# A change to a kernel

A Trainium2 kernel in Tile for eight cores. Each change is traced through the code before it is run; then its result is given, and at the end why.

## The inputs

From the reference program:

~~~python
D_MODEL = 2048
BATCH = 1
SEQ = 256
DEPTH = 1
CHUNK = 128
A_GROUPS = 8
A_WIDTH = 1024
A_GROUP_DIM = A_WIDTH // A_GROUPS
B_HEADS = 8
B_HEAD_DIM = 128
B_WIDTH = B_HEADS * B_HEAD_DIM
Q_BLOCK = 128
N_EXPERTS = 32
TOP_K = 4
D_EXPERT = 512
SWIGLU_LIMIT = 7.0
SWIGLU_ALPHA = 1.702
DEEPNORM_ALPHA = (2.0 * DEPTH) ** 0.25
DEEPNORM_BETA = (8.0 * DEPTH) ** -0.25
LN_EPS = 1e-5
NEG_INF = -1e30
IN_SPLITS = (A_WIDTH, 2 * A_WIDTH, 2 * A_WIDTH + B_WIDTH, 2 * A_WIDTH + 2 * B_WIDTH,
             2 * A_WIDTH + 3 * B_WIDTH, 2 * A_WIDTH + 3 * B_WIDTH + B_HEADS,
             2 * A_WIDTH + 3 * B_WIDTH + B_HEADS + D_MODEL)
IN_COLS = 2 * A_WIDTH + 3 * B_WIDTH + B_HEADS + 2 * D_MODEL
kernel_name = "hybrid_sgu_fox_moe_deepnorm_adaln"
_drawn_inputs = setup_float32
def setup_float32(seed: int = 0) -> dict:
    key = jax.random.key(0)
    ks = jax.random.split(key, 24)
    L, D, E, F = DEPTH, D_MODEL, N_EXPERTS, D_EXPERT
    def nrm(k, shape, scale):
        return jax.random.normal(k, shape, jnp.float32) * scale
    tril = jnp.tril(jnp.ones((CHUNK, CHUNK), jnp.float32))
    return {
        "x": nrm(ks[0], (BATCH, SEQ, D), 1.0),
        "c": nrm(ks[1], (BATCH, D), 1.0),
        "w_ada": nrm(ks[2], (L, D, 6 * D), 0.1 * D ** -0.5),
        "b_ada": nrm(ks[3], (L, 6 * D), 0.02),
        "w_in": nrm(ks[4], (L, D, IN_COLS), D ** -0.5),
        "b_f": 2.0 + nrm(ks[5], (L, B_HEADS), 0.5),
        "sgu_ln_g": 1.0 + nrm(ks[6], (L, A_GROUPS, A_GROUP_DIM), 0.02),
        "spatial_w": tril * nrm(ks[7], (L, A_GROUPS, CHUNK, CHUNK), CHUNK ** -0.5),
        "spatial_b": 1.0 + nrm(ks[8], (L, A_GROUPS, CHUNK), 0.02),
        "w_proj_a": nrm(ks[9], (L, A_WIDTH, D), A_WIDTH ** -0.5),
        "w_proj_b": nrm(ks[10], (L, B_WIDTH, D), B_WIDTH ** -0.5),
        "w_o": nrm(ks[11], (L, D, D), DEEPNORM_BETA * D ** -0.5),
        "ln1_g": 1.0 + nrm(ks[12], (L, D), 0.02),
        "ln1_b": nrm(ks[13], (L, D), 0.02),
        "router_w": nrm(ks[14], (L, D, E), D ** -0.5),
        "router_b": nrm(ks[15], (L, E), 0.01),
        "w_gate": nrm(ks[16], (L, E, D, F), D ** -0.5),
        "b_gate": nrm(ks[17], (L, E, F), 0.02),
        "w_up": nrm(ks[18], (L, E, D, F), D ** -0.5),
        "b_up": nrm(ks[19], (L, E, F), 0.02),
        "w_down": nrm(ks[20], (L, E, F, D), DEEPNORM_BETA * F ** -0.5),
        "b_down": nrm(ks[21], (L, E, D), 0.02),
        "ln2_g": 1.0 + nrm(ks[22], (L, D), 0.02),
        "ln2_b": nrm(ks[23], (L, D), 0.02),
    }
def setup_float32(seed=0):
    import zlib
    import numpy as np
    out = dict(_drawn_inputs(seed))
    spreads = {}
    factors = {'sgu_ln_g': 5.105,
     'spatial_b': 7.315,
     'router_b': 2.717,
     'b_gate': 8.0,
     'b_up': 8.0,
     'b_down': 6.401,
     'ln2_g': 2.831,
     'ln2_b': 2.879}
    for name, (base, spread) in spreads.items():
        noise = np.random.default_rng([zlib.crc32(name.encode()), seed]).standard_normal(out[name].shape)
        drawn = base * np.exp(spread * noise) if base else spread * noise
        out[name] = __import__('jax').numpy.asarray(drawn.astype(out[name].dtype))
    for name, factor in factors.items():
        out[name] = (out[name] * factor).astype(out[name].dtype)
    return out
def setup_inputs():
    return {k: jnp.asarray(v).astype(jnp.bfloat16) for k, v in setup_float32(0).items()}
~~~

## The kernel

This version passes the check below. Parts that the changes do not touch are left out, as marked.

~~~python
import contextlib
from concourse import mybir
import concourse.bass as bass
AX = ("core_a", "core_b", "hbm")
BF = mybir.dt.bfloat16
F32 = mybir.dt.float32
ALU = mybir.AluOpType
ACT = mybir.ActivationFunctionType
XAX = mybir.AxisListType.X
GROUPS = [list(range(8))]
ALPHA = 2.0 ** 0.25
EPS = 1e-5
C = 128
def input_shard_spec():
    return {
        "b_f": (None, AX),
        "sgu_ln_g": (None, AX, None),
        "spatial_w": (None, AX, None, None),
        "spatial_b": (None, AX, None),
        "w_proj_a": (None, None, AX),
        "w_proj_b": (None, None, AX),
        "w_o": (None, None, AX),
# ... lines 23 to 30 left out
def kernel(tc, ins, outs):
    nc = tc.nc
    V, A, G, T = nc.vector, nc.scalar, nc.gpsimd, nc.tensor
    out = outs[0]
    pid_sp = nc.sync.partition_id()
    pid_v = nc.vector.partition_id()
    hist = []
    depth_now = [3]
    def load(dst, src, depth=None):
        depth = depth or depth_now[0]
        i = nc.sync.dma_start(out=dst, in_=src)
        if len(hist) >= depth:
            tc.add_manual_dep(
                i.ins, hist[-depth].ins.name,
                mybir.DependencyInfo(mybir.DependencyClass.Sync, mybir.DependencyReason.DATA),
                reason="keep the DMA queue shallow")
        hist.append(i)
        return i
    def small(dst, src):
        nc.sync.dma_start(out=dst, in_=src)
    with contextlib.ExitStack() as es:
        wp = es.enter_context(tc.sbuf_pool(name="wts", bufs=14))
        mp = es.enter_context(tc.sbuf_pool(name="mid", bufs=5))
        sp0 = es.enter_context(tc.sbuf_pool(name="one", bufs=1))
        pp = es.enter_context(tc.psum_pool(name="ps", bufs=8))
        es.enter_context(tc.manual_schedule(engines={mybir.EngineType.PE}))
        shared = {"t2": 4, "t1": 8, "o": 2, "keep": 1, "lnv": 1}
# ... lines 58 to 66 left out
        class sp:
            @staticmethod
            def tile(shape, dt, name):
                tag = tags.get(name)
                if tag:
                    return sp0.tile(shape, dt, name=name, tag=tag, bufs=shared[tag])
                return sp0.tile(shape, dt, name=name)
        def bank(dt=F32):
            return pp.tile([128, 512 if dt == F32 else 1024], dt, name="bank", tag="bank")
        def wtile(shape, name):
            return wp.tile(shape, BF, name=name, tag="w")
        def mtile(shape, name):
            return mp.tile(shape, BF, name=name, tag="m")
        def ada_src(j):
            return ins["w_ada"][0, :, bass.ds(pid_sp * 256 + j * 2048, 256)].rearrange("(k p) f -> p k f", p=128)
        def win_src(col, n):
            return ins["w_in"][0, :, bass.ds(col, n)].rearrange("(k p) f -> p k f", p=128)
        def parts(dst, src, n=16, p=4):
            for i in range(p):
                load(dst[:, i * n // p:(i + 1) * n // p], src[:, i * n // p:(i + 1) * n // p])
        vecc = sp.tile([16, 128], BF, name="vecc")
        small(vecc[:], ins["c"][0, :].rearrange("(k p) -> k p", p=128))
        x = mtile([128, 2, 2048], "x")
        for tt in range(2):
            for h in range(2):
                load(x[:, tt, h * 1024:(h + 1) * 1024], ins["x"][0, tt * 128:(tt + 1) * 128, h * 1024:(h + 1) * 1024])
        bada = sp.tile([6, 256], BF, name="bada")
        small(bada[:], ins["b_ada"][0, :].rearrange("(j r) -> j r", j=6)[:, bass.ds(pid_sp * 256, 256)])
        ada = [None] * 6
        def load_ada(j):
            ada[j] = wtile([128, 16, 256], "ada%d" % j)
            parts(ada[j], ada_src(j))
        load_ada(0)
        load_ada(1)
        wg = []
        def load_g(ab):
            wg.append(wtile([128, 16, 256], "wg%d" % ab))
            parts(wg[ab], win_src(pid_sp * 256 + (5128, 7176)[ab], 256))
# ... lines 105 to 108 left out
        bft = sp.tile([128, 1], BF, name="bft")
# ... lines 110 to 115 left out
        sw = sp.tile([128, 128], BF, name="sw")
        small(sw[:], ins["spatial_w"][0, 0])
        sb = sp.tile([128, 128], BF, name="sb")
        small(sb[:], ins["spatial_b"][0, 0].partition_broadcast(128))
        parts(wau[:, 1], win_src(pid_sp * 128, 128), p=2)
        vecs = sp.tile([65, 128], BF, name="vecs")
# ... lines 122 to 130 left out
        rw = sp.tile([128, 2, 32], BF, name="rw")
        small(rw[:], ins["router_w"][0].rearrange("(m p) e -> p m e", p=128))
        rb = sp.tile([128, 32], BF, name="rb")
# ... lines 134 to 138 left out
        bd = sp.tile([128, 512], BF, name="bd")
        for n in range(4):
            small(bd[32 * n:32 * n + 4, :], ins["b_down"][0, :, n * 512:(n + 1) * 512])
        def load_lnv(which):
            t = sp.tile([128, 2, 512], BF, name="lnv")
            for i, nm in enumerate((which + "_g", which + "_b")):
                for c4 in range(4):
                    small(t[32 * c4:32 * c4 + 32, i, :], ins[nm][0, c4 * 512:(c4 + 1) * 512].partition_broadcast(32))
            return t
        lnv1 = load_lnv("ln1")
        xT = mtile([128, 16, 256], "xT")
        yabf = mtile([128, 2, 8, 256], "yabf")
        mg = mtile([128, 2, 8, 256], "mg")
        yf = mtile([128, 2, 8, 2, 128], "yf")
        modf = sp.tile([128, 8, 2, 2], F32, name="modf")
        ABf = sp.tile([128, 8, 4], F32, name="ABf")
        abf = sp.tile([128, 8, 64], F32, name="abf")
        g2c = sp.tile([128, 8, 2], F32, name="g2c")
        lpf = sp.tile([128, 8, 70], F32, name="lpf")
        ident2 = sp.tile([128, 2, 256], BF, name="ident2")
        V.memset(ident2[:], 0.0)
        for tt in range(2):
            G.affine_select(out=ident2[:, tt, :], in_=ident2[:, tt, :], pattern=[[-1, 256]],
                            compare_op=ALU.not_equal, fill=1.0, base=tt * 128, channel_multiplier=1)
        ident = ident2[:, 0, 0:128]
        onesf = sp.tile([128, 128], F32, name="onesf")
        V.memset(onesf[:], 1.0)
        onesb = sp.tile([128, 128], BF, name="onesb")
        V.memset(onesb[:], 1.0)
        first = es.enter_context(contextlib.ExitStack())
        cc = first.enter_context(tc.collective(
            replica_groups=GROUPS, shared_outs=[modf[:], yabf[:], mg[:], yf[:], ABf[:], abf[:], lpf[:]], sems=9))
        s1, s2a, s2b, s3a, s3b, s1b, s4a, s4b, s4c = cc.sems
        U = sp.tile([128, 128], F32, name="U")
        G.affine_select(out=U[:], in_=onesf[:], pattern=[[1, 128]], compare_op=ALU.is_ge, fill=0.0,
                        base=0, channel_multiplier=-1)
        Ub = sp.tile([128, 128], BF, name="Ub")
        G.affine_select(out=Ub[:], in_=onesb[:], pattern=[[1, 128]], compare_op=ALU.is_ge, fill=0.0,
                        base=0, channel_multiplier=-1)
        Us = sp.tile([128, 128], BF, name="Us")
        G.affine_select(out=Us[:], in_=onesb[:], pattern=[[1, 128]], compare_op=ALU.is_gt, fill=0.0,
                        base=0, channel_multiplier=-1)
        Mneg = sp.tile([128, 128], BF, name="Mneg")
        V.memset(Mneg[:], 0.0)
        G.affine_select(out=Mneg[:], in_=Mneg[:], pattern=[[-1, 128]], compare_op=ALU.is_ge, fill=-1e30,
                        base=0, channel_multiplier=1)
        iof = sp.tile([128, C], F32, name="iof")
        G.iota(iof[:], pattern=[[1, C]], base=0, channel_multiplier=0, allow_small_or_imprecise_dtypes=True)
        nhalf = sp.tile([128, 2], F32, name="nhalf")
        V.memset(nhalf[:], -0.5)
        def rsqrt(dst, v, n):
            V.tensor_scalar(dst, v, EPS, None, ALU.add)
            G.tensor_tensor(dst, dst, nhalf[:, 0:n], ALU.pow)
        pv = bank(BF)
        T.transpose(pv[:, 0:16], vecc[:], ident[0:16, 0:16])
        cT_ = sp.tile([128, 16], F32, name="cT_")
        V.tensor_copy(cT_[:], pv[:, 0:16])
        th = sp.tile([128, 16], F32, name="th")
        A.activation(th[:], cT_[:], ACT.Tanh, scale=0.5)
        c2 = sp.tile([128, 16], F32, name="c2")
        V.tensor_scalar(c2[:], cT_[:], 0.5, None, ALU.mult)
        cond = sp.tile([128, 16], BF, name="cond")
# ... lines 201 to 212 left out
        bTt = sp.tile([128, 12], F32, name="bTt")
        V.tensor_copy(bTt[:], pvb[:, 0:12])
        bT = bTt[:].rearrange("p (m j) -> p j m", m=2)
        def mod_cols(pm, c, j):
            for m in range(2):
                for k in range(16):
                    T.matmul(pm[:, 2 * c + m:2 * c + m + 1], lhsT=ada[j][:, k, m * 128:(m + 1) * 128],
                             rhs=cond[:, k:k + 1], start=(k == 0), stop=(k == 15))
# ... lines 221 to 223 left out
        mod = sp.tile([128, 2, 2], F32, name="mod")
        V.tensor_tensor(mod[:, 0, :], pm[:, 0:2], bT[:, 0, :], ALU.add)
        V.scalar_tensor_tensor(mod[:, 1, :], pm[:, 2:4], 1.0, bT[:, 1, :], ALU.add, ALU.add)
        inc = cc.remote_dma_broadcast_einops(
            modf[:].rearrange("p r j m -> p r (j m)"), mod[:].rearrange("p j m -> p (j m)"),
            remote_sem=s1, repeat="R p f -> S p R f")
        cc.wait_inc(s1, inc, acquire=[modf[:]])
        hT = mtile([128, 16, 256], "hT")
        for k in range(16):
# ... lines 233 to 237 left out
        axo = sp.tile([128, 2, 256], F32, name="axo")
        vg = sp.tile([128, 2, 128], F32, name="vg")
        vb = sp.tile([128, 2, 128], BF, name="vb")
        fx = sp.tile([128, 2], F32, name="fx")
        def ztok(w, n):
            pz = bank()
            for tt in range(2):
                for k in range(16):
                    T.matmul(pz[:, tt * n:(tt + 1) * n], lhsT=hT[:, k, tt * 128:(tt + 1) * 128], rhs=w[:, k, :],
                             start=(k == 0), stop=(k == 15))
            return pz[:, 0:2 * n].rearrange("p (a f) -> p a f", a=2)
        def zT(w, cols, pz=None, off=0):
            pz = pz or bank()
            for i in range(off, off + cols // 128):
                for k in range(16):
                    T.matmul(pz[:, i * 256:(i + 1) * 256], lhsT=w[:, k, i * 128:(i + 1) * 128], rhs=hT[:, k, :],
                             start=(k == 0), stop=(k == 15))
            return pz
        qT = sp.tile([128, 256], BF, name="qT")
        kT = sp.tile([128, 256], BF, name="kT")
        uT = sp.tile([128, 256], F32, name="uT")
# ... lines 259 to 262 left out
        nab = sp.tile([128, 2], F32, name="nab")
        V.scalar_tensor_tensor(nab[:], fx[:], -1.0, fx[:], ALU.mult, ALU.min)
        en = sp.tile([128, 2], F32, name="en")
        A.activation(en[:], nab[:], ACT.Exp)
        ln = sp.tile([128, 2], F32, name="ln")
        A.activation(ln[:], en[:], ACT.Ln, bias=1.0)
        mn = sp.tile([128, 2], F32, name="mn")
        V.tensor_scalar(mn[:], fx[:], 0.0, None, ALU.min)
        nlf = sp.tile([128, 2], F32, name="nlf")
        V.tensor_tensor(nlf[:], ln[:], mn[:], ALU.subtract)
        nlb = sp.tile([128, 2, 128], F32, name="nlb")
        for tt in range(2):
# ... lines 275 to 289 left out
        P = sp.tile([128, 3, 128], BF, name="P")
        for qb, (pb, n) in enumerate(((ps, 128), (ps1, 256))):
            nmx = sp.tile([128, 1], F32, name="nmx%d" % qb)
            V.tensor_reduce(nmx[:], pb[:, 0:n], XAX, ALU.max, negate=True)
            pe = sp.tile([128, 256], F32, name="pe%d" % qb)
            sm = sp.tile([128, 1], F32, name="sm%d" % qb)
            A.activation(pe[:, 0:n], pb[:, 0:n], ACT.Exp, bias=nmx[:], accum_out=sm[:])
            ri = sp.tile([128, 1], F32, name="ri%d" % qb)
            V.reciprocal(ri[:], sm[:])
            V.tensor_scalar(P[:, qb:2 * qb + 1, :].rearrange("p a t -> p (a t)"), pe[:, 0:n], ri[:], None, ALU.mult)
        gate = sp.tile([128, 2, 2, 256], F32, name="gate")
        def gates(ab, pz):
            th2 = sp.tile([128, 512], F32, name="th2")
            A.activation(th2[:], pz[:], ACT.Tanh, scale=0.5)
            V.tensor_scalar(gate[:, ab].rearrange("p m t -> p (m t)"), th2[:], 0.5, 0.5, ALU.mult, ALU.add)
# ... lines 305 to 308 left out
        vT = sp.tile([128, 65], F32, name="vT")
        V.tensor_copy(vT[:], pv[:, 0:65])
        yab = sp.tile([128, 2, 256], BF, name="yab")
        vn = sp.tile([128, 2, 128], BF, name="vn")
        for tt in range(2):
            st = sp.tile([128, 6], F32, name="st%d" % tt)
            V.bn_stats(st[:], vg[:, tt, :])
            mv = sp.tile([128, 2], F32, name="mv%d" % tt)
            V.bn_aggr(mv[:], st[:])
            rs = sp.tile([128, 1], F32, name="rs%d" % tt)
# ... lines 319 to 322 left out
        wT = sp.tile([128, 128], BF, name="wT")
# ... lines 324 to 327 left out
        PT = sp.tile([128, 3, 128], BF, name="PT")
# ... lines 329 to 336 left out
        inc = cc.remote_dma_broadcast_einops(yabf[:, 1], yab[:, 1], remote_sem=s2b, repeat="R p f -> S p R f")
        cc.wait_inc(s2b, inc, acquire=[yabf[:, 1]])
        pgb = zT(wg[1], 128)
        pmix = bank()
        for tt in range(2):
            T.matmul(pmix[:, tt * 128:(tt + 1) * 128], lhsT=vn[:, tt, :], rhs=wT[:], start=True, stop=True)
        ymix = sp.tile([128, 2, 128], F32, name="ymix")
        for tt in range(2):
            V.scalar_tensor_tensor(ymix[:, tt, :], pmix[:, tt * 128:(tt + 1) * 128], vT[:, 64:65], sb[:], ALU.mult, ALU.add)
        V.tensor_tensor(yab[:, 0, :], ymix[:].rearrange("p a t -> p (a t)"), uT[:], ALU.mult)
        inc = cc.remote_dma_broadcast_einops(yabf[:, 0], yab[:, 0], remote_sem=s2a, repeat="R p f -> S p R f")
        cc.wait_inc(s2a, inc, acquire=[yabf[:, 0]])
        gates(0, pga)
        gates(1, zT(wg[1], 128, pgb, 1))
        V.tensor_scalar(axo[:], xT[:, bass.ds(pid_v * 2, 2), :], ALPHA, None, ALU.mult)
        mo = sp.tile([128, 2, 256], BF, name="mo")
        pps = [bank() for m in range(2)]
        def proj(ab, m):
            for g in range(8):
                T.matmul(pps[m][:, ab * 256:(ab + 1) * 256], lhsT=wpr[:, ab, g, m * 128:(m + 1) * 128],
                         rhs=yabf[:, ab, g, :], start=(g == 0), stop=(g == 7))
        proj(1, 0)
        proj(1, 1)
        for m in range(2):
            proj(0, m)
            t1 = sp.tile([128, 2, 256], F32, name="t1")
            V.tensor_tensor(t1[:], pps[m][:].rearrange("p (a t) -> p a t", a=2), gate[:, :, m, :], ALU.mult)
            V.tensor_tensor(mo[:, m, :], t1[:, 0, :], t1[:, 1, :], ALU.add)
            inc = cc.remote_dma_broadcast_einops(mg[:, m], mo[:, m, :], remote_sem=(s3a, s3b)[m], repeat="R p f -> S p R f")
            cc.wait_inc((s3a, s3b)[m], inc, acquire=[mg[:, m]])
        yT = sp.tile([128, 2, 256], F32, name="yT")
        lp = sp.tile([128, 2, 35], F32, name="lp")
        yb = sp.tile([128, 2, 256], BF, name="yb")
        yo = sp.tile([128, 2, 2, 128], BF, name="yo")
        pmo = [bank() for m in range(2)]
        pm2 = bank()
        lno = sp.tile([128, 2, 2], F32, name="lno")
        V.tensor_copy(lno[:], vT[:, 0:32].rearrange("p (a k) -> p a k", a=2)[:, :, bass.ds(pid_v * 2, 2)])
        def mix(m, mk):
            for r in range(8):
                T.matmul(pmo[m][:, 0:256], lhsT=wo[:, 2 * r + mk, m * 128:(m + 1) * 128], rhs=mg[:, mk, r, :],
                         start=(mk == 0 and r == 0), stop=(mk == 1 and r == 7))
        def evac(m):
            V.scalar_tensor_tensor(yT[:, m, :], pmo[m][:, 0:256], g1[:, m:m + 1], axo[:, m, :], ALU.mult, ALU.add)
            V.tensor_copy(yb[:, m, :], yT[:, m, :])
        def send_y(m):
            pyt = bank(BF)
            for tt in range(2):
                T.transpose(pyt[:, tt * 128:(tt + 1) * 128], yb[:, m, tt * 128:(tt + 1) * 128], ident)
            V.tensor_copy(yo[:, m].rearrange("p a t -> p (a t)"), pyt[:, 0:256])
            for tt in range(2):
                sq = sp.tile([128, 128], BF, name="sq%d%d" % (m, tt))
                A.activation(sq[:], pyt[:, tt * 128:(tt + 1) * 128], ACT.Square, accum_out=lp[:, tt, 33 + m:34 + m])
            sem = (s4b, s4c)[m]
            i = cc.remote_dma_broadcast_einops(yf[:, m].rearrange("p r a j -> p r (a j)"), yo[:, m].rearrange("p a t -> p (a t)"),
                                               remote_sem=sem, repeat="R p f -> S p R f")
            cc.wait_inc(sem, i, acquire=[yf[:, m]])
        mix(0, 0)
        mix(1, 0)
# ... lines 396 to 398 left out
        g1 = sp.tile([128, 2], F32, name="g1")
# ... lines 400 to 404 left out
        sc2 = sp.tile([128, 2], F32, name="sc2")
        V.scalar_tensor_tensor(sc2[:], pm2[:, 4:6], 1.0, bT[:, 4, :], ALU.add, ALU.add)
        AB = sp.tile([128, 2, 2], F32, name="AB")
        V.tensor_tensor(AB[:], lno[:], sc2[:].unsqueeze(1).to_broadcast([128, 2, 2]), ALU.mult)
        abrw = sp.tile([128, 2, 2, 32], F32, name="abrw")
        arw = sp.tile([128, 2, 33], F32, name="arw")
# ... lines 411 to 415 left out
        for tt in range(2):
# ... lines 417 to 420 left out
        i1 = cc.remote_dma_broadcast_einops(lpf[:], lp[:].rearrange("p a f -> p (a f)"), remote_sem=s4a, repeat="R p f -> S p R f")
        cc.wait_inc(s4a, i1, acquire=[lpf[:]])
        mod_cols(pm2, 1, 3)
        V.tensor_tensor(AB[:, 1, :], AB[:, 1, :], pm2[:, 2:4], ALU.add)
# ... lines 425 to 428 left out
        pab = bank()
        for m in range(2):
            T.matmul(pab[:, 0:64], lhsT=onesf[:], rhs=abrw[:, m].rearrange("p a e -> p (a e)"), start=(m == 0), stop=(m == 1))
        abp = sp.tile([128, 64], F32, name="abp")
        V.tensor_copy(abp[:], pab[:, 0:64])
        inc = cc.remote_dma_broadcast_einops(abf[:], abp[:], remote_sem=s1b, repeat="R p f -> S p R f")
        inc += cc.remote_dma_broadcast_einops(ABf[:], AB[:].rearrange("p a m -> p (a m)"),
                                              remote_sem=s1b, repeat="R p f -> S p R f")
        cc.wait_inc(s1b, inc, acquire=[ABf[:], abf[:]])
        first.close()
        wgt, wut, wdt = {}, {}, {}
        for e in range(4):
            depth_now[0] = 3 if e == 0 else 6
            for nm, d in (("w_gate", wgt), ("w_up", wut)):
                src = ins[nm][0, e].rearrange("(k p) f -> p k f", p=128)
                d[e] = []
# ... lines 445 to 450 left out
            for h in range(2):
                t = wtile([128, 2, 4, 512], "w_down%d%d" % (e, h))
                for j in range(2):
                    n = 2 * h + j
                    parts(t[:, j], src[:, :, n * 512:(n + 1) * 512], 4, 2)
                wdt[e].append(t)
        tot = sp.tile([128, 2, 35], F32, name="tot")
        V.tensor_reduce(tot[:].rearrange("p a f -> p (a f)"), lpf[:].rearrange("p r f -> p f r"), XAX, ALU.add)
        mu = sp.tile([128, 2], F32, name="mu")
        V.tensor_scalar(mu[:], tot[:, :, 32], 1.0 / 2048, None, ALU.mult)
        nmu = sp.tile([128, 2], F32, name="nmu")
        V.tensor_scalar(nmu[:], tot[:, :, 32], -1.0 / 2048, None, ALU.mult)
        m2 = sp.tile([128, 2], F32, name="m2")
        V.tensor_tensor(m2[:], mu[:], mu[:], ALU.mult)
        var = sp.tile([128, 2], F32, name="var")
        V.scalar_tensor_tensor(var[:], tot[:, :, 33], 1.0 / 2048, m2[:], ALU.mult, ALU.subtract)
        V.scalar_tensor_tensor(var[:], tot[:, :, 34], 1.0 / 2048, var[:], ALU.mult, ALU.add)
        rstd = sp.tile([128, 2], F32, name="rstd")
        rsqrt(rstd[:], var[:], 2)
        yn = mtile([128, 2, 2048], "yn")
        for tt in range(2):
            V.tensor_scalar(yn[:, tt, :].rearrange("p (r m j) -> p m r j", r=8, m=2), yf[:, :, :, tt, :],
                            mu[:, tt:tt + 1], rstd[:, tt:tt + 1], ALU.subtract, ALU.mult)
        abs_ = sp.tile([128, 64], F32, name="abs")
        V.tensor_reduce(abs_[:], abf[:].rearrange("p r f -> p f r"), XAX, ALU.add)
        V.tensor_tensor(abs_[:, 32:64], abs_[:, 32:64], rb[:], ALU.add)
        lg = sp.tile([128, 2, 36], F32, name="lg")
        V.memset(lg[:], 3e38)
        t8 = sp.tile([128, 2, 8], F32, name="t8")
        rep = sp.tile([128, 2, 36], F32, name="rep")
        nm8 = sp.tile([128, 2], F32, name="nm8")
        ex = sp.tile([128, 2, 32], F32, name="ex")
        msk = sp.tile([128, 2, 32], F32, name="msk")
        sme = sp.tile([128, 2], F32, name="sme")
        cmb = sp.tile([128, 2, 32], F32, name="cmb")
        lt = sp.tile([128, 2, 32], F32, name="lt")
        for tt in range(2):
# ... lines 488 to 492 left out
        for tt in range(2):
            V.match_replace(rep[:, tt, :], t8[:, tt, :], lg[:, tt, :], -3e38)
            A.activation(ex[:, tt, :], lg[:, tt, 0:32], ACT.Exp, bias=nm8[:, tt:tt + 1])
        V.tensor_tensor(msk[:], rep[:, :, 0:32], lg[:, :, 0:32], ALU.not_equal)
        for tt in range(2):
            V.scalar_tensor_tensor(cmb[:, tt, :], ex[:, tt, :], 1.0, msk[:, tt, :], ALU.mult, ALU.mult,
                                   accum_out=sme[:, tt:tt + 1])
        rse = sp.tile([128, 2], F32, name="rse")
        V.reciprocal(rse[:], sme[:])
        cl = sp.tile([128, 2, 4], F32, name="cl")
        ml = sp.tile([128, 2, 4], F32, name="ml")
        V.tensor_copy(ml[:], msk[:, :, bass.ds(pid_v * 4, 4)])
        V.tensor_copy(cl[:], cmb[:, :, bass.ds(pid_v * 4, 4)])
        for tt in range(2):
            V.tensor_scalar(cl[:, tt, :], cl[:, tt, :], rse[:, tt:tt + 1], None, ALU.mult)
        mlb = sp.tile([128, 2, 4], BF, name="mlb")
        V.tensor_copy(mlb[:], ml[:])
        ppos = bank()
        T.matmul(ppos[:, 0:4], lhsT=Us[:], rhs=mlb[:, 0, :], start=True, stop=True)
        T.matmul(ppos[:, 4:8], lhsT=onesb[:], rhs=mlb[:, 0, :], start=True, stop=False)
        T.matmul(ppos[:, 4:8], lhsT=Us[:], rhs=mlb[:, 1, :], start=False, stop=True)
        pos = sp.tile([128, 2, 4], F32, name="pos")
        V.scalar_tensor_tensor(pos[:], ppos[:, 0:8].rearrange("p (a e) -> p a e", a=2), 1.0, ml[:], ALU.add, ALU.mult)
        V.tensor_scalar(pos[:], pos[:], -1.0, None, ALU.add)
        S = sp.tile([128, 8, C], BF, name="S")
        for tt in range(2):
            V.tensor_tensor(S[:, 4 * tt:4 * tt + 4, :], iof[:].unsqueeze(1).to_broadcast([128, 4, C]),
                            pos[:, tt, :].unsqueeze(2).to_broadcast([128, 4, C]), ALU.is_equal)
        xg = [mtile([128, 8, 4 * C], "xg%d" % h) for h in range(2)]
        for k in range(16):
            pg = bank()
# ... lines 524 to 533 left out
        bu1 = sp.tile([128, 4, 4], F32, name="bu1")
        V.tensor_scalar(bu1[:], bgu[:, 1], 1.0, None, ALU.add)
        def gate_half(e):
            gg = sp.tile([128, 4, C], F32, name="gg")
            tg = sp.tile([128, 4, C], F32, name="tg")
            for ft in range(4):
                pgu = bank()
                for k in range(16):
                    T.matmul(pgu[:, 0:C], lhsT=wgt[e][k // 8][:, k % 8, ft * 128:(ft + 1) * 128],
                             rhs=xg[k // 8][:, k % 8, e * C:(e + 1) * C], start=(k == 0), stop=(k == 15))
                V.tensor_scalar(gg[:, ft, :], pgu[:, 0:C], bgu[:, 0, e, ft:ft + 1], 7.0, ALU.add, ALU.min)
            for h in range(2):
                g_, t_ = (t[:, 2 * h:2 * h + 2, :].rearrange("p f s -> p (f s)") for t in (gg, tg))
                A.activation(t_, g_, ACT.Tanh, scale=0.851)
                V.scalar_tensor_tensor(t_, t_, 1.0, g_, ALU.add, ALU.mult)
            return tg
        def up_half(e, tg):
            uu = sp.tile([128, 4, C], F32, name="uu")
            act = sp.tile([128, 4, C], BF, name="act")
            for ft in range(4):
                pgu = bank()
                for k in range(16):
                    T.matmul(pgu[:, 0:C], lhsT=wut[e][k // 8][:, k % 8, ft * 128:(ft + 1) * 128],
                             rhs=xg[k // 8][:, k % 8, e * C:(e + 1) * C], start=(k == 0), stop=(k == 15))
                V.tensor_scalar(uu[:, ft, :], pgu[:, 0:C], bu1[:, e, ft:ft + 1], 8.0, ALU.add, ALU.min)
                V.scalar_tensor_tensor(act[:, ft, :], uu[:, ft, :], -6.0, tg[:, ft, :], ALU.max, ALU.mult)
            return act
        def down(act, wd, n):
            pd = bank()
            for ft in range(4):
                T.matmul(pd[:], lhsT=act[:, ft, :], rhs=wd[n // 2][:, n % 2, ft, :], start=(ft == 0), stop=(ft == 3))
            return pd
        def combine(e, o_ap, n, t2):
            pc = bank()
            b_ap = base[:, t2, n * 512:(n + 1) * 512]
            if e == 0:
                rows = slice(32 * n, 32 * n + 4)
                T.matmul(pc[:], lhsT=cT[rows, t2, :], rhs=bd[rows, :], start=True, stop=False, tile_position=(32 * n, 0))
            T.matmul(pc[:], lhsT=WT[:, e, t2, :], rhs=o_ap, start=(e > 0), stop=True)
            if e == 0:
                A.copy(b_ap, pc[:])
            else:
                V.tensor_tensor(b_ap, pc[:], b_ap, ALU.add)
        rv = mtile([128, 8, 512], "rv")
        fin = mtile([128, 2, 8, 256], "fin")
        base = mtile([128, 2, 2048], "base")
        cc = es.enter_context(tc.collective(replica_groups=GROUPS, shared_outs=[rv[:], fin[:], g2c[:]], sems=7))
        mod_cols(pm2, 3, 5)
        g2o = sp.tile([128, 2], F32, name="g2o")
        V.scalar_tensor_tensor(g2o[:], pm2[:, 6:8], 1.0, bT[:, 5, :], ALU.add, ALU.add)
        inc = cc.remote_dma_broadcast_einops(g2c[:], g2o[:], remote_sem=cc.sems[6], repeat="R p f -> S p R f")
        cc.wait_inc(cc.sems[6], inc, acquire=[g2c[:]])
        act = up_half(0, gate_half(0))
        SC = sp.tile([128, 8, C], BF, name="SC")
        clh = sp.tile([128, 8], F32, name="clh")
# ... lines 589 to 594 left out
        WT = sp.tile([128, 4, 2, 128], BF, name="WT")
        for t2 in range(2):
            V.tensor_copy(WT[:, :, t2, :].rearrange("p e (s a) -> p e s a", a=16),
                          pwt[:].rearrange("p (e s t a) -> p t e s a", e=4, t=2, a=16)[:, t2])
        clb = sp.tile([128, 2, 4, 32], BF, name="clb")
# ... lines 600 to 603 left out
        for tt in range(2):
            T.transpose(pct[:, tt * 128:(tt + 1) * 128], clb[:, tt].rearrange("p n e -> p (n e)"), ident)
        cT = sp.tile([128, 2, 128], BF, name="cT")
        for t2 in range(2):
            V.tensor_copy(cT[:, t2, :].rearrange("p (s a) -> p s a", a=16),
                          pct[:, 0:256].rearrange("p (s t a) -> p t s a", t=2, a=16)[:, t2])
        sel = sp.tile([128, 2, 32], BF, name="sel")
        V.tensor_copy(sel[:], ident2[:, :, bass.ds(pid_v * 32, 32)])
        px1 = bank()
        for c4 in range(4):
# ... lines 614 to 616 left out
        x1a = sp.tile([128, 512], F32, name="x1a")
# ... lines 618 to 620 left out
        lnv2 = load_lnv("ln2")
        g32 = sp.tile([128, 32], F32, name="g32")
        V.tensor_reduce(g32[:], ident.rearrange("p (c j) -> p j c", c=4), XAX, ALU.add)
        G4 = sp.tile([128, 128], F32, name="G4")
        V.tensor_scalar(G4[:].rearrange("p (c j) -> p c j", c=4), g32[:].unsqueeze(1).to_broadcast([128, 4, 32]),
                        0.25, None, ALU.mult)
        g2d = sp0.tile([128, 16, 128], BF, name="g2d", tag="o", bufs=shared["o"])
        V.tensor_tensor(g2d[:], ident.unsqueeze(1).to_broadcast([128, 16, 128]),
                        g2c[:].rearrange("p r m -> p (r m)").unsqueeze(2).to_broadcast([128, 16, 128]), ALU.mult)
        g2v = sp.tile([128, 2048], BF, name="g2v")
# ... lines 631 to 638 left out
        for e in range(4):
            if e > 0:
                tg = gate_half(e)
# ... lines 642 to 645 left out
            if e < 3:
                prev = sp.tile([128, 2048], BF, name="o")
# ... lines 648 to 650 left out
        o3s = {}
        def last_down(n):
            pd = down(act, wdt[3], n)
            o3s[n] = sp.tile([128, 512], BF, name="o3")
            V.tensor_tensor(o3s[n][:], pd[:], g2v[:, n * 512:(n + 1) * 512], ALU.mult)
        def last_combine(n):
            cols = slice(n * 512, (n + 1) * 512)
            snd = sp0.tile([128, 2, 512], BF, name="snd", tag="t2", bufs=shared["t2"])
            for t2 in range(2):
                pc = bank()
                T.matmul(pc[:], lhsT=ident, rhs=base[:, t2, cols], start=True, stop=False)
                T.matmul(pc[:], lhsT=WT[:, 3, t2, :], rhs=o3s[n][:], start=False, stop=True)
                (V.tensor_copy if t2 else A.copy)(snd[:, t2, :], pc[:])
            inc = cc.remote_dma_broadcast_einops(
                rv[32 * n:32 * n + 32], snd[:], remote_sem=cc.sems[n],
                rearrange="R (S a) T f -> S (T a) R f", sizes={"a": 16})
            cc.wait_inc(cc.sems[n], inc, acquire=[rv[32 * n:32 * n + 32]])
        def last_sum(n):
            for r in range(8):
                T.matmul(pf[32 * n:32 * n + 32, :], lhsT=ident[32 * n:32 * n + 32, 32 * n:32 * n + 32],
                         rhs=rv[32 * n:32 * n + 32, r, :], start=(r == 0), stop=(r == 7),
                         tile_position=(32 * n, 32 * n))
        pf = bank()
        last_down(0)
# ... lines 675 to 680 left out
        last_combine(3)
        for n in range(4):
            last_sum(n)
        y2 = sp.tile([128, 512], F32, name="y2")
        V.tensor_tensor(y2[:], pf[:], x1a[:], ALU.add)
        st2 = sp.tile([128, 6], F32, name="st2")
        V.bn_stats(st2[:], y2[:])
        mv2 = sp.tile([128, 2], F32, name="mv2")
        V.bn_aggr(mv2[:], st2[:])
        V.scalar_tensor_tensor(mv2[:, 1:2], mv2[:, 0:1], mv2[:, 0:1], mv2[:, 1:2], ALU.mult, ALU.add)
        pst = bank()
        T.matmul(pst[:, 0:2], lhsT=G4[:], rhs=mv2[:], start=True, stop=True)
        ms = sp.tile([128, 2], F32, name="ms")
        V.tensor_copy(ms[:], pst[:, 0:2])
        v2 = sp.tile([128, 1], F32, name="v2")
        V.scalar_tensor_tensor(v2[:], ms[:, 0:1], ms[:, 0:1], ms[:, 1:2], ALU.mult, ALU.subtract)
        r2 = sp.tile([128, 1], F32, name="r2")
        V.tensor_scalar(v2[:], v2[:], -1.0, EPS, ALU.mult, ALU.add)
        G.tensor_tensor(r2[:], v2[:], nhalf[:, 0:1], ALU.pow)
        V.scalar_tensor_tensor(y2[:], y2[:], ms[:, 0:1], lnv2[:, 0, :], ALU.subtract, ALU.mult)
        fo = sp.tile([128, 2, 256], BF, name="fo")
        for h in range(2):
            V.scalar_tensor_tensor(fo[:, h], y2[:, h * 256:(h + 1) * 256], r2[:], lnv2[:, 1, h * 256:(h + 1) * 256],
                                   ALU.mult, ALU.add)
            inc = cc.remote_dma_broadcast_einops(fin[:, h], fo[:, h], remote_sem=cc.sems[4 + h], repeat="R p f -> S p R f")
            cc.wait_inc(cc.sems[4 + h], inc, acquire=[fin[:, h]])
# ... lines 707 to 712 left out
~~~

## The check

Each version is built for the chip and then run in the instruction-level simulator with its race detector on. The run must end, and the outputs must be finite and agree with the reference within bounds. A version can fail by a data race, a semaphore race, a deadlock, NaN or inf, wrong values, a read of memory that it has not written, or a refusal by the build. The simulator fills memory that was never written with NaN and refuses most reads of bytes that still belong to an earlier tile. Tile gives a tile its slot at its first write; tiles of one tag take their slots in the order in which the code first writes them, while other ready work may be reordered; a deadlock over slots is found when the kernel is built.

## Change 1, to the kernel above

~~~diff
--- before.py
+++ after.py
@@ -142,8 +142,7 @@
         def load_lnv(which):
             t = sp.tile([128, 2, 512], BF, name="lnv")
             for i, nm in enumerate((which + "_g", which + "_b")):
-                for c4 in range(4):
-                    small(t[32 * c4:32 * c4 + 32, i, :], ins[nm][0, c4 * 512:(c4 + 1) * 512].partition_broadcast(32))
+                small(t[:, i, :], ins[nm][0, :].rearrange("(c f) -> c f", c=4).unsqueeze(1).to_broadcast([4, 32, 512]))
             return t
         lnv1 = load_lnv("ln1")
         xT = mtile([128, 16, 256], "xT")
@@ -183,7 +182,10 @@
         G.affine_select(out=Mneg[:], in_=Mneg[:], pattern=[[-1, 128]], compare_op=ALU.is_ge, fill=-1e30,
                         base=0, channel_multiplier=1)
         iof = sp.tile([128, C], F32, name="iof")
-        G.iota(iof[:], pattern=[[1, C]], base=0, channel_multiplier=0, allow_small_or_imprecise_dtypes=True)
+        G.iota(iof[:], pattern=[[1, C]], base=1, channel_multiplier=0, allow_small_or_imprecise_dtypes=True)
+        epsr = sp.tile([1, 3], F32, name="epsr")
+        V.memset(epsr[:], 0.0)
+        V.memset(epsr[:, 1:2], EPS)
         nhalf = sp.tile([128, 2], F32, name="nhalf")
         V.memset(nhalf[:], -0.5)
         def rsqrt(dst, v, n):
@@ -430,7 +432,7 @@
         for m in range(2):
             T.matmul(pab[:, 0:64], lhsT=onesf[:], rhs=abrw[:, m].rearrange("p a e -> p (a e)"), start=(m == 0), stop=(m == 1))
         abp = sp.tile([128, 64], F32, name="abp")
-        V.tensor_copy(abp[:], pab[:, 0:64])
+        A.copy(abp[:], pab[:, 0:64])
         inc = cc.remote_dma_broadcast_einops(abf[:], abp[:], remote_sem=s1b, repeat="R p f -> S p R f")
         inc += cc.remote_dma_broadcast_einops(ABf[:], AB[:].rearrange("p a m -> p (a m)"),
                                               remote_sem=s1b, repeat="R p f -> S p R f")
@@ -438,7 +440,7 @@
         first.close()
         wgt, wut, wdt = {}, {}, {}
         for e in range(4):
-            depth_now[0] = 3 if e == 0 else 6
+            depth_now[0] = 4 if e == 0 else 6
             for nm, d in (("w_gate", wgt), ("w_up", wut)):
                 src = ins[nm][0, e].rearrange("(k p) f -> p k f", p=128)
                 d[e] = []
@@ -452,7 +454,11 @@
                 t = wtile([128, 2, 4, 512], "w_down%d%d" % (e, h))
                 for j in range(2):
                     n = 2 * h + j
-                    parts(t[:, j], src[:, :, n * 512:(n + 1) * 512], 4, 2)
+                    if (e, n) == (3, 3):
+                        for c0 in (0, 256):
+                            load(t[:, j, :, c0:c0 + 256], src[:, :, n * 512 + c0:n * 512 + c0 + 256])
+                    else:
+                        parts(t[:, j], src[:, :, n * 512:(n + 1) * 512], 4, 2)
                 wdt[e].append(t)
         tot = sp.tile([128, 2, 35], F32, name="tot")
         V.tensor_reduce(tot[:].rearrange("p a f -> p (a f)"), lpf[:].rearrange("p r f -> p f r"), XAX, ALU.add)
@@ -468,9 +474,13 @@
         rstd = sp.tile([128, 2], F32, name="rstd")
         rsqrt(rstd[:], var[:], 2)
         yn = mtile([128, 2, 2048], "yn")
-        for tt in range(2):
-            V.tensor_scalar(yn[:, tt, :].rearrange("p (r m j) -> p m r j", r=8, m=2), yf[:, :, :, tt, :],
-                            mu[:, tt:tt + 1], rstd[:, tt:tt + 1], ALU.subtract, ALU.mult)
+        nmr = sp.tile([128, 1], F32, name="nmr")
+        V.tensor_tensor(nmr[:], nmu[:, 1:2], rstd[:, 1:2], ALU.mult)
+        def ynv(tt):
+            return yn[:, tt, :].rearrange("p (r m j) -> p m r j", r=8, m=2), yf[:, :, :, tt, :]
+        V.tensor_scalar(*ynv(0), mu[:, 0:1], rstd[:, 0:1], ALU.subtract, ALU.mult)
+        for m in range(2):
+            A.activation(ynv(1)[0][:, m], ynv(1)[1][:, m], ACT.Identity, bias=nmr[:], scale=rstd[:, 1:2])
         abs_ = sp.tile([128, 64], F32, name="abs")
         V.tensor_reduce(abs_[:], abf[:].rearrange("p r f -> p f r"), XAX, ALU.add)
         V.tensor_tensor(abs_[:, 32:64], abs_[:, 32:64], rb[:], ALU.add)
@@ -494,30 +504,27 @@
             V.match_replace(rep[:, tt, :], t8[:, tt, :], lg[:, tt, :], -3e38)
             A.activation(ex[:, tt, :], lg[:, tt, 0:32], ACT.Exp, bias=nm8[:, tt:tt + 1])
         V.tensor_tensor(msk[:], rep[:, :, 0:32], lg[:, :, 0:32], ALU.not_equal)
+        mlb = sp.tile([128, 2, 4], BF, name="mlb")
+        V.tensor_copy(mlb[:], msk[:, :, bass.ds(pid_v * 4, 4)])
+        ppos = bank()
+        T.matmul(ppos[:, 0:4], lhsT=Us[:], rhs=mlb[:, 0, :], start=True, stop=True)
+        T.matmul(ppos[:, 4:8], lhsT=onesb[:], rhs=mlb[:, 0, :], start=True, stop=False)
+        T.matmul(ppos[:, 4:8], lhsT=Us[:], rhs=mlb[:, 1, :], start=False, stop=True)
+        pos = sp.tile([128, 2, 4], F32, name="pos")
+        V.scalar_tensor_tensor(pos[:], ppos[:, 0:8].rearrange("p (a e) -> p a e", a=2), 1.0, mlb[:], ALU.add, ALU.mult)
+        S = sp.tile([128, 8, C], BF, name="S")
+        for tt in range(2):
+            V.tensor_tensor(S[:, 4 * tt:4 * tt + 4, :], iof[:].unsqueeze(1).to_broadcast([128, 4, C]),
+                            pos[:, tt, :].unsqueeze(2).to_broadcast([128, 4, C]), ALU.is_equal)
         for tt in range(2):
             V.scalar_tensor_tensor(cmb[:, tt, :], ex[:, tt, :], 1.0, msk[:, tt, :], ALU.mult, ALU.mult,
                                    accum_out=sme[:, tt:tt + 1])
         rse = sp.tile([128, 2], F32, name="rse")
         V.reciprocal(rse[:], sme[:])
         cl = sp.tile([128, 2, 4], F32, name="cl")
-        ml = sp.tile([128, 2, 4], F32, name="ml")
-        V.tensor_copy(ml[:], msk[:, :, bass.ds(pid_v * 4, 4)])
         V.tensor_copy(cl[:], cmb[:, :, bass.ds(pid_v * 4, 4)])
         for tt in range(2):
             V.tensor_scalar(cl[:, tt, :], cl[:, tt, :], rse[:, tt:tt + 1], None, ALU.mult)
-        mlb = sp.tile([128, 2, 4], BF, name="mlb")
-        V.tensor_copy(mlb[:], ml[:])
-        ppos = bank()
-        T.matmul(ppos[:, 0:4], lhsT=Us[:], rhs=mlb[:, 0, :], start=True, stop=True)
-        T.matmul(ppos[:, 4:8], lhsT=onesb[:], rhs=mlb[:, 0, :], start=True, stop=False)
-        T.matmul(ppos[:, 4:8], lhsT=Us[:], rhs=mlb[:, 1, :], start=False, stop=True)
-        pos = sp.tile([128, 2, 4], F32, name="pos")
-        V.scalar_tensor_tensor(pos[:], ppos[:, 0:8].rearrange("p (a e) -> p a e", a=2), 1.0, ml[:], ALU.add, ALU.mult)
-        V.tensor_scalar(pos[:], pos[:], -1.0, None, ALU.add)
-        S = sp.tile([128, 8, C], BF, name="S")
-        for tt in range(2):
-            V.tensor_tensor(S[:, 4 * tt:4 * tt + 4, :], iof[:].unsqueeze(1).to_broadcast([128, 4, C]),
-                            pos[:, tt, :].unsqueeze(2).to_broadcast([128, 4, C]), ALU.is_equal)
         xg = [mtile([128, 8, 4 * C], "xg%d" % h) for h in range(2)]
         for k in range(16):
             pg = bank()
@@ -574,16 +581,20 @@
                 A.copy(b_ap, pc[:])
             else:
                 V.tensor_tensor(b_ap, pc[:], b_ap, ALU.add)
-        rv = mtile([128, 8, 512], "rv")
+        rv = mtile([128, 4096], "rv")
         fin = mtile([128, 2, 8, 256], "fin")
         base = mtile([128, 2, 2048], "base")
-        cc = es.enter_context(tc.collective(replica_groups=GROUPS, shared_outs=[rv[:], fin[:], g2c[:]], sems=7))
+        cc = es.enter_context(tc.collective(replica_groups=GROUPS, shared_outs=[rv[:], fin[:], g2c[:]], sems=8))
         mod_cols(pm2, 3, 5)
         g2o = sp.tile([128, 2], F32, name="g2o")
         V.scalar_tensor_tensor(g2o[:], pm2[:, 6:8], 1.0, bT[:, 5, :], ALU.add, ALU.add)
-        inc = cc.remote_dma_broadcast_einops(g2c[:], g2o[:], remote_sem=cc.sems[6], repeat="R p f -> S p R f")
-        cc.wait_inc(cc.sems[6], inc, acquire=[g2c[:]])
+        inc = cc.remote_dma_broadcast_einops(g2c[:], g2o[:], remote_sem=cc.sems[7], repeat="R p f -> S p R f")
+        cc.wait_inc(cc.sems[7], inc, acquire=[g2c[:]])
+        g2d = sp0.tile([128, 16, 128], BF, name="g2d", tag="o", bufs=shared["o"])
+        G.tensor_tensor(g2d[:], ident.unsqueeze(1).to_broadcast([128, 16, 128]),
+                        g2c[:].rearrange("p r m -> p (r m)").unsqueeze(2).to_broadcast([128, 16, 128]), ALU.mult)
         act = up_half(0, gate_half(0))
+        tg1 = gate_half(1)
         SC = sp.tile([128, 8, C], BF, name="SC")
         clh = sp.tile([128, 8], F32, name="clh")
         V.tensor_scalar(clh[:], cl[:].rearrange("p a e -> p (a e)"), 0.5, None, ALU.mult)
@@ -624,9 +635,6 @@
         G4 = sp.tile([128, 128], F32, name="G4")
         V.tensor_scalar(G4[:].rearrange("p (c j) -> p c j", c=4), g32[:].unsqueeze(1).to_broadcast([128, 4, 32]),
                         0.25, None, ALU.mult)
-        g2d = sp0.tile([128, 16, 128], BF, name="g2d", tag="o", bufs=shared["o"])
-        V.tensor_tensor(g2d[:], ident.unsqueeze(1).to_broadcast([128, 16, 128]),
-                        g2c[:].rearrange("p r m -> p (r m)").unsqueeze(2).to_broadcast([128, 16, 128]), ALU.mult)
         g2v = sp.tile([128, 2048], BF, name="g2v")
         for n in range(4):
             pg2 = bank()
@@ -638,7 +646,7 @@
         prev = None
         for e in range(4):
             if e > 0:
-                tg = gate_half(e)
+                tg = tg1 if e == 1 else gate_half(e)
                 for n in range(4):
                     for t2 in range(2):
                         combine(e - 1, prev[:, n * 512:(n + 1) * 512], n, t2)
@@ -648,29 +656,45 @@
                 for n in range(4):
                     pd = down(act, wdt[e], n)
                     V.tensor_tensor(prev[:, n * 512:(n + 1) * 512], pd[:], g2v[:, n * 512:(n + 1) * 512], ALU.mult)
+        ra = sp.tile([128, 16], F32, name="ra")
+        V.tensor_reduce(ra[:], ident.rearrange("p (r a) -> p a r", r=8), XAX, ALU.add)
+        rsel = sp.tile([128, 2, 32], BF, name="rsel")
+        V.memset(rsel[:], 0.0)
+        for t2 in range(2):
+            V.tensor_copy(rsel[:, t2, 16 * t2:16 * t2 + 16], ra[:])
+        chunks = ((0, 512), (512, 512), (1024, 512), (1536, 256), (1792, 256))
         o3s = {}
-        def last_down(n):
-            pd = down(act, wdt[3], n)
-            o3s[n] = sp.tile([128, 512], BF, name="o3")
-            V.tensor_tensor(o3s[n][:], pd[:], g2v[:, n * 512:(n + 1) * 512], ALU.mult)
-        def last_combine(n):
-            cols = slice(n * 512, (n + 1) * 512)
-            snd = sp0.tile([128, 2, 512], BF, name="snd", tag="t2", bufs=shared["t2"])
+        def last_down(c):
+            c0, w = chunks[c]
+            pd = bank()
+            for ft in range(4):
+                T.matmul(pd[:, 0:w], lhsT=act[:, ft, :], rhs=wdt[3][c0 // 1024][:, c0 // 512 % 2, ft, c0 % 512:c0 % 512 + w],
+                         start=(ft == 0), stop=(ft == 3))
+            o3s[c] = sp.tile([128, 512], BF, name="o3")
+            V.tensor_tensor(o3s[c][:, 0:w], pd[:, 0:w], g2v[:, c0:c0 + w], ALU.mult)
+        def last_combine(c):
+            c0, w = chunks[c]
+            snd = sp0.tile([128, 2, w], BF, name="snd", tag="t2", bufs=shared["t2"])
             for t2 in range(2):
                 pc = bank()
-                T.matmul(pc[:], lhsT=ident, rhs=base[:, t2, cols], start=True, stop=False)
-                T.matmul(pc[:], lhsT=WT[:, 3, t2, :], rhs=o3s[n][:], start=False, stop=True)
-                (V.tensor_copy if t2 else A.copy)(snd[:, t2, :], pc[:])
-            inc = cc.remote_dma_broadcast_einops(
-                rv[32 * n:32 * n + 32], snd[:], remote_sem=cc.sems[n],
-                rearrange="R (S a) T f -> S (T a) R f", sizes={"a": 16})
-            cc.wait_inc(cc.sems[n], inc, acquire=[rv[32 * n:32 * n + 32]])
-        def last_sum(n):
-            for r in range(8):
-                T.matmul(pf[32 * n:32 * n + 32, :], lhsT=ident[32 * n:32 * n + 32, 32 * n:32 * n + 32],
-                         rhs=rv[32 * n:32 * n + 32, r, :], start=(r == 0), stop=(r == 7),
-                         tile_position=(32 * n, 32 * n))
+                T.matmul(pc[:, 0:w], lhsT=ident, rhs=base[:, t2, c0:c0 + w], start=True, stop=False)
+                T.matmul(pc[:, 0:w], lhsT=WT[:, 3, t2, :], rhs=o3s[c][:, 0:w], start=False, stop=True)
+                (V.tensor_copy if t2 else A.copy)(snd[:, t2, :], pc[:, 0:w])
+            dst = rv[:, 2 * c0:2 * c0 + 2 * w].rearrange("p (t f) -> p t f", t=2)
+            inc = cc.remote_dma_broadcast_einops(dst, snd[:], remote_sem=cc.sems[c],
+                                                 rearrange="R (S a) T f -> S (R a) T f", sizes={"a": 16})
+            cc.wait_inc(cc.sems[c], inc, acquire=[dst])
+        def last_sum(c):
+            c0, w = chunks[c]
+            n = c0 // 512
+            for f0 in range(0, w, 256):
+                dst = (pf, pf2)[(c0 + f0) // 256 % 2]
+                for t2 in range(2):
+                    r0 = 2 * c0 + t2 * w + f0
+                    T.matmul(dst[32 * n:32 * n + 32, 0:256], lhsT=rsel[:, t2, :], rhs=rv[:, r0:r0 + 256],
+                             start=(t2 == 0), stop=(t2 == 1), tile_position=(0, 32 * n))
         pf = bank()
+        pf2 = bank()
         last_down(0)
         last_down(1)
         last_combine(0)
@@ -678,27 +702,34 @@
         last_combine(1)
         last_down(3)
         last_combine(2)
+        last_down(4)
         last_combine(3)
-        for n in range(4):
-            last_sum(n)
+        last_combine(4)
+        pst = bank()
+        T.matmul(pst[:, 0:3], lhsT=onesf[0:1, :], rhs=epsr[:], start=True, stop=False)
+        for c in range(5):
+            last_sum(c)
         y2 = sp.tile([128, 512], F32, name="y2")
-        V.tensor_tensor(y2[:], pf[:], x1a[:], ALU.add)
-        st2 = sp.tile([128, 6], F32, name="st2")
-        V.bn_stats(st2[:], y2[:])
-        mv2 = sp.tile([128, 2], F32, name="mv2")
-        V.bn_aggr(mv2[:], st2[:])
+        st2 = sp.tile([128, 2, 6], F32, name="st2")
+        for h in range(2):
+            cs = slice(256 * h, 256 * h + 256)
+            V.tensor_tensor(y2[:, cs], (pf, pf2)[h][:, 0:256], x1a[:, cs], ALU.add)
+            V.bn_stats(st2[:, h, :], y2[:, cs])
+        mv2 = sp.tile([128, 3], F32, name="mv2")
+        V.bn_aggr(mv2[:, 0:2], st2[:])
         V.scalar_tensor_tensor(mv2[:, 1:2], mv2[:, 0:1], mv2[:, 0:1], mv2[:, 1:2], ALU.mult, ALU.add)
-        pst = bank()
-        T.matmul(pst[:, 0:2], lhsT=G4[:], rhs=mv2[:], start=True, stop=True)
-        ms = sp.tile([128, 2], F32, name="ms")
-        V.tensor_copy(ms[:], pst[:, 0:2])
+        V.tensor_scalar(mv2[:, 2:3], mv2[:, 0:1], -1.0, None, ALU.mult)
+        T.matmul(pst[:, 0:3], lhsT=G4[:], rhs=mv2[:], start=False, stop=True)
+        ms = sp.tile([128, 3], F32, name="ms")
+        V.tensor_copy(ms[:], pst[:, 0:3])
         v2 = sp.tile([128, 1], F32, name="v2")
-        V.scalar_tensor_tensor(v2[:], ms[:, 0:1], ms[:, 0:1], ms[:, 1:2], ALU.mult, ALU.subtract)
+        V.scalar_tensor_tensor(v2[:], ms[:, 0:1], ms[:, 2:3], ms[:, 1:2], ALU.mult, ALU.add)
         r2 = sp.tile([128, 1], F32, name="r2")
-        V.tensor_scalar(v2[:], v2[:], -1.0, EPS, ALU.mult, ALU.add)
         G.tensor_tensor(r2[:], v2[:], nhalf[:, 0:1], ALU.pow)
-        V.scalar_tensor_tensor(y2[:], y2[:], ms[:, 0:1], lnv2[:, 0, :], ALU.subtract, ALU.mult)
         fo = sp.tile([128, 2, 256], BF, name="fo")
+        for h in range(2):
+            cs = slice(256 * h, 256 * h + 256)
+            V.scalar_tensor_tensor(y2[:, cs], y2[:, cs], ms[:, 0:1], lnv2[:, 0, cs], ALU.subtract, ALU.mult)
         for h in range(2):
             V.scalar_tensor_tensor(fo[:, h], y2[:, h * 256:(h + 1) * 256], r2[:], lnv2[:, 1, h * 256:(h + 1) * 256],
                                    ALU.mult, ALU.add)
~~~

### Trace

1. The diff, in order.
 - `load_lnv`: four DMAs per vector into `t[32*c4:...]` become one into `t[:, i, :]`, with a broadcast source.
 - `iof` starts at 1; new `epsr` [1,3] holds 0, EPS, 0.
 - `abp` is evacuated by ScalarE; the first expert's DMA depth goes from 3 to 4; the last `w_down` block is loaded in two column halves.
 - `yn` token half 1 moves to ScalarE through the new `nmr`.
 - `mlb`, `ppos`, `pos`, `S` move up; `ml` and the "-1" on `pos` go.
 - `rv` becomes [128, 4096]; the second collective gets 8 semaphores; `g2c` uses `cc.sems[7]`.
 - `g2d` moves up and to GpSimd; `tg1 = gate_half(1)` is hoisted.
 - The tail: five chunks on `cc.sems[c]`, new `rsel`, `pf2`, early `pst`, three-column statistics.

2. The `lnv` load. The source is [4, 32, 512] with step 0 on the middle dim and the target is [128, 512]: 65536 elements each, and in order c, copy, f the row 32c+s receives columns c*512 to c*512+511. That is the old placement. The SBUF side takes its partitions from dim 0, one row per step. The ranks differ; whether the DMA builder balances them is not settled by printed lines. A source may repeat, by the Trainium skill's DMA page. The values are right; a small doubt over the shapes stays open.

3. Routing. `iof` is now 1..128. `pos` = (rank + 1) * mask, so the first chosen token has 1 and meets `iof` column 0, the 128th meets column 127. An unchosen token has 0 and meets nothing, where it had -1 before. `mlb` holds 0 or 1, exact in BF. `ppos[:, 4:8]` keeps its onesb start and Us add; the neighbouring group on columns 0:4 closes before it opens. `msk` is written before `mlb` reads it. No printed line still reads `ml`. This agrees.

4. `yn`. For tt = 1, `nmr` = nmu * rstd = -mu*rstd, and Identity gives yf*rstd - mu*rstd, the same as (yf - mu)*rstd. `ynv(1)[0][:, m]` is [128, 8, 128], and so is `yf[:, m, :, 1, :]`. `nmu` and `rstd` are both written above. `A.copy(abp[:], pab[:, 0:64])` reads PSUM and writes SBUF, legal on ScalarE. Closed.

5. The split weight block. At (3, 3) h = 1 and j = 1, `t[:, 1, :, 0:256]` takes columns 1536..1791 and the second load takes 1792..2047. All four k are covered, and there are still two loads. The depth of 4 indexes `hist[-4]`, guarded by the length test. Closed.

6. `g2d` on GpSimd: inputs `ident` and `g2c` and the output are all in SBUF, so the lack of a PSUM port does not matter. `g2c` is acquired by `cc.wait_inc(cc.sems[7], ...)` just before. The tag "o" has two slots; `g2d` still precedes all of `prev`. For `tg1`, the PE order becomes gate 0, up 0, gate 1; gate 1's weights are the seventh and eighth expert tiles of 14 slots, so they need no later expert's release. The tags of `gg`, `tg`, `SC` and `x1a` stand in left-out lines, so slot pressure there cannot be formed.

7. The send layout. Sender R gives receiver S its partitions 16S..16S+15, which land on 16R..16R+15. For chunk 0, `dst` is `rv[:, 0:1024]` as [128, 2, 512]; chunk 3 is 3072:3584; chunk 4 is 3584:4096. They are disjoint and end at 4096. `ra[p, a]` is 1 where p % 16 = a, so `rsel[:, t2]` sums the eight senders into row 16*t2 + a and zeros the other sixteen. The two t2 matmuls add to 32 complete rows.

8. Banks in `last_sum`. Chunk 0 puts f0 = 0 in `pf` and 256 in `pf2`, quadrant 0. Chunk 2 does so in quadrant 2. Chunk 3 has 1536/256 = 6, so `pf`; chunk 4 has 7, so `pf2`; both use quadrant 3. Every (bank, quadrant) pair has one group, closed before the next begins. The zero region is bank by quadrant, by the Trainium skill's PSUM page, so no start flag clears another's sum. K is 128 in each, so all share one row tile.

9. The statistics. `pst` opens with ones times `epsr`, which leaves EPS in column 1. It has its own bank, so the `last_sum` starts leave its bits alone, and G4 adds later. Column 2 is -mean, so v2 = mean*(-mean) + E[y²] + EPS. `bn_aggr` over two groups of 256 gives the mean and variance of 512. `mv2[:, 2:3]` is written before the matmul reads it. Closed.

10. Semaphores of the second collective. The chunks loop c = 0, 1, 2, 3, 4 through `remote_sem=cc.sems[c]`; `g2c` takes 7. The final send is not in the diff and still reads `remote_sem=cc.sems[4 + h]`, so h = 0 uses 4 and h = 1 uses 5. Does anything share? Index 4 now has two users: chunk 4's partial sums and `fin[:, 0]`. Index 6 has none. Before the change the chunks ended at 3, so 4 and 5 were free.

11. Can the two uses mix? Suppose each of eight senders adds u to a receiver's semaphore 4 for chunk 4, so the first wait needs 8u, and the fin wait a later total. Core P can send `fin[:, 0]` once P itself has received all eight chunk-4 pieces and done `last_sum(4)`. That says nothing about Q's piece for core S: Q's broadcast has a separate destination at each core. At S the count may then be 7u from chunk 4 plus u from P's fin, which is 8u, and `cc.wait_inc(cc.sems[4], inc, acquire=[dst])` passes with Q's rows of `rv[:, 3584:4096]` not landed. Does any wait between forbid this? P's fin needs S's chunk-4 piece at P, which S sends before waiting; it does not need S to have finished receiving. Nothing printed between `last_combine(4)` and the fin send makes P wait on S's receipt. The Trainium skill's DMA page states the same arithmetic: with two DMAs in flight on one semaphore, the later one's increments can fill the earlier one's count.

12. Does the double use on `s1b` excuse it? There the two incs are summed and awaited once, so the order of arrival does not matter. On index 4 there are two separate waits with different meanings. The fault therefore stands.

13. Ranking. The wait on `cc.sems[4]` after chunk 4 can be met by increments of the later `fin[:, 0]` broadcast from another core; that holds by the structure of the code, and a race detector looks for exactly such a wait. A resulting stale read of `rv` would be a consequence on some schedules only. The shape of the `lnv` DMA and the unseen tags are possible build matters, with no line that proves them. The forecast is a semaphore race on index 4.

Verdict before the run: it fails with a semaphore race (chance of passing: 5 in 100).

### Result

The version failed with a semaphore race.

~~~text
concourse.bass_interp.WorkerRaceCondition: Worker process crashed during simulation: 1 (exit code 1), 2 (exit code 1), 3 (exit code 1), 5 (exit code 1), 6 (exit code 1), 7 (exit code 1), 8 (exit code 1)
Worker 1 raised bass_rust.SemaphoreRace: core 2 (I-2203) increments semaphore 105:collective_4_88 from 34 to 36 and is ordered neither after PE's earlier waits for it nor after every update those waits counted: on hardware it may be what one of them saw instead.
(The other workers' errors are in this exception's `raised`, and on stderr.)
~~~

## Trying a fix

Steps 10 and 11 found it. Semaphore 105:collective_4_88 fits `cc.sems[4]`: core 2's increment from 34 to 36 fits a `fin[:, 0]` send that PE's waits for chunk 4, before `last_sum(4)`, could count. Each `fin` half needs its own slot; 5 and 6 are otherwise unused.

~~~diff
--- before.py
+++ after.py
@@ -734,6 +734,6 @@
             V.scalar_tensor_tensor(fo[:, h], y2[:, h * 256:(h + 1) * 256], r2[:], lnv2[:, 1, h * 256:(h + 1) * 256],
                                    ALU.mult, ALU.add)
-            inc = cc.remote_dma_broadcast_einops(fin[:, h], fo[:, h], remote_sem=cc.sems[4 + h], repeat="R p f -> S p R f")
-            cc.wait_inc(cc.sems[4 + h], inc, acquire=[fin[:, h]])
+            inc = cc.remote_dma_broadcast_einops(fin[:, h], fo[:, h], remote_sem=cc.sems[5 + h], repeat="R p f -> S p R f")
+            cc.wait_inc(cc.sems[5 + h], inc, acquire=[fin[:, h]])
             for c4 in range(4):
                 c0 = c4 * 512 + h * 256
~~~

Chunks then use slots 0 to 4, the two `fin` halves 5 and 6, and `g2c` 7, which are exactly the eight semaphores requested. Each slot has one broadcast and one announced wait, so no later send can fill an earlier count. No space or instruction is added. What remains is a fault that the race hid, such as wrong values in the rebuilt tail; steps 7 to 9 check that arithmetic, so the risk is small. Chance of passing: 93 in 100.

The patched version passed the check.

The run confirms that moving the `fin` halves to slots 5 and 6 clears the race, and that the change's rebuilt tail gives values within bounds; the patched version was not run on a chip. For the check the patch cures the fault: each announced count has its own slot. It adds no order and gives up no part of the change. No other printed place needs the same mend.

## Why change 1 failed

The rule comes from the message: another core's increment that the earlier waits on its semaphore did not count must be ordered after those waits, or after every update that those waits counted. Before the change the chunks ended at index 3, so indices 4 and 5 belonged to `fin` alone. The message names no buffer; that the increment is a `fin[:, 0]` send follows from the code, where index 4 has no later user.

On a chip. By the code and the DMA page the result on a chip can be harmed: on some schedules a core's wait for chunk 4 is met by another core's `fin[:, 0]` increment and `last_sum(4)` sums rows of `rv` that have not landed (not run).

The trace in hindsight. The forecast was right, by the real cause. Steps 10 and 11 decided it: index 4 has two users, index 6 none, and no printed wait ties one core's `fin` send to another core's receipt.

Step 11 is false in "`cc.wait_inc(cc.sems[4], inc, acquire=[dst])` passes": that call executes nothing, and PE's reads of `rv` in `last_sum(4)` wait for the count. The stale rows of steps 11 and 13 were not shown by any run.

The passing run settles the doubts over the `lnv` shapes in step 2 and the slots in step 6, whose tags rested on left-out lines: the patched version, with both, was built and passed.

To carry over. When a change adds a chunk to a loop that indexes a collective's semaphores, list every use of each index, including sends outside the edited lines such as `cc.sems[4 + h]`, and, where two separately awaited counts share one, check that every increment of the later count is ordered after the earlier waits or after all the increments that those waits counted; otherwise give the later count its own index.
